# A change to a kernel

A Trainium2 kernel in raw Bass. Each change is traced through the code before it is run; then its result is given, and at the end why.

## The inputs

From the reference program:

~~~python
D_MODEL = 1024
BATCH = 1
SEQ = 256
DEPTH = 2
N_A = DEPTH // 2
N_B = DEPTH - N_A
D_FF = 2816
D_RNN = 1280
N_GATE_BLOCKS = 5
GATE_BW = D_RNN // N_GATE_BLOCKS
CONV_WIDTH = 4
LRU_C = 8.0
N_HEADS = 16
HEAD_DIM = D_MODEL // N_HEADS
DILATION_PAIRS = ((128, 1), (512, 4), (2048, 16))
N_GROUPS = len(DILATION_PAIRS)
DEEPNORM_ALPHA = float((2 * DEPTH) ** 0.25)
DEEPNORM_BETA = float((8 * DEPTH) ** -0.25)
LN_EPS = 1e-5
NEG_INF = -1e30
N_META = 16
CHUNK = 128
PAD = (-N_META) % CHUNK
RET_HEADS = 4
RET_DK = 48
RET_DV = 96
RET_QK = RET_HEADS * RET_DK
RET_W = RET_HEADS * RET_DV
POOL_WINDOWS = (2, 4, 8, 16)
POOL_GROUP = 64
POOL_W = len(POOL_WINDOWS) * POOL_GROUP
FOX_HEADS = 6
FOX_DH = 64
FOX_W = FOX_HEADS * FOX_DH
D_MIX = RET_W + POOL_W + FOX_W
IN_SPLITS = (RET_QK, RET_QK, RET_W, RET_W, POOL_W, FOX_W, FOX_W, FOX_W, FOX_HEADS)
D_IN = sum(IN_SPLITS)
D_FF_2 = -(-8 * D_MODEL // (3 * 256)) * 256
ROPE_BASE = 10000.0
NEG_INF_2 = -1e30
def setup_inputs(seed=0):
    out = dict(first_inputs(seed))
    for name, value in second_inputs(seed + 1).items():
        if name != "x":
            out[name + "_2"] = value
    return out
def setup_inputs(seed=0):
    import zlib
    import numpy as np
    out = dict(_drawn_inputs(seed))
    spreads = {}
    factors = {'rg_conv_b': 5.294,
     'rg_gate_b': 8.0,
     'ln_emb_g_2': 5.212,
     'ln_emb_b_2': 5.05,
     'ret_gn_g_2': 8.0,
     'ln1_g_2': 3.87,
     'ln1_b_2': 3.765,
     'ln2_g_2': 4.111,
     'ln2_b_2': 3.903}
    for name, (base, spread) in spreads.items():
        noise = np.random.default_rng([zlib.crc32(name.encode()), seed]).standard_normal(out[name].shape)
        drawn = base * np.exp(spread * noise) if base else spread * noise
        out[name] = __import__('jax').numpy.asarray(drawn.astype(out[name].dtype))
    for name, factor in factors.items():
        out[name] = (out[name] * factor).astype(out[name].dtype)
    return out
~~~

## The kernel

This version passes the check below. Parts that the changes do not touch are left out, as marked.

~~~python
import numpy as np
import concourse.bass as bass
from concourse import mybir
P = 128
D = 1024
KD = D // P
SEQ = 256
META = 16
TOK = SEQ + META
FF = 2816
KF = FF // P
HALF_F = KF // 2
RNN = 1280
KR = RNN // P
GATE_BLOCKS = 5
# ... lines 16 to 22 left out
HEADS = 16
GROUPS = 3
PAIRS = HEADS // 2
HD = 64
DILATIONS = ((128, 1), (512, 4), (2048, 16))
SCORES = P + SEQ
RET_HEADS, RET_DK, RET_DV = 4, 48, 96
# ... lines 30 to 32 left out
FOX_HEADS, FOX_W = 6, 384
LOGIT_ROW = RET_DV
LOGIT_ROWS = 2 * FOX_HEADS
# ... lines 36 to 38 left out
SLOTS = 4
# ... lines 40 to 42 left out
QT = (112, 96, 64)
QT_AT = (0, 112, 208)
KEY_COLS = tuple(TOK - a for a in QT_AT)
KEY_AT = (0, TOK, TOK + KEY_COLS[1])
KEYS_ALL = sum(KEY_COLS)
FOX_COLS = tuple(a + n for a, n in zip(QT_AT, QT))
FOX_AT = (0, FOX_COLS[0], FOX_COLS[0] + FOX_COLS[1])
FOX_SCORES = sum(FOX_COLS)
MIX_K = RET_HEADS + 2 + 3
MIX_ORDER = ([("gate", 0)] + [("rot", n) for n in range(4)] + [("vr", n) for n in range(3)] + [("k", 0), ("q", 0)]
             + [("v", n) for n in range(3)] + [("k", 1), ("q", 1), ("k", 2), ("q", 2), ("pool", 0), ("pool", 1)]
# ... lines 54 to 60 stand in the diff
C_CB = C_CW + CONV * KR
C_GB = C_CB + KR
C_LAM = C_GB + 2 * KR
C_GN = C_LAM + KR
C_PS = C_GN + LAYERS_2 * RET_HEADS
# ... lines 66 to 80 stand in the diff
        self.name, self.chunks, self.tiles, self.units = name, chunks, tiles, units
        self.cols = tiles * P
        self.n0 = self.u0 = 0
# ... lines 84 to 92 left out
    for st in s:
        st.n0, st.u0 = n, u
# ... lines 95 to 100 left out
def build(nc, x_in, meta_in, par_in, con_in, bias_in, con2_in, poolw_in, weights, out):
    fp32, fp32r = mybir.dt.float32, mybir.dt.float32r
    ALU, ACT = mybir.AluOpType, mybir.ActivationFunctionType
    AX = mybir.AxisListType
# ... lines 105 to 111 left out
    def place(name, free, dtype=fp32):
        t = nc.alloc_sbuf_tensor_at(name, [P, *free], dtype, offset=cursor[0])
        cursor[0] += -(-4 * int(np.prod(free)) // 32) * 32
        assert cursor[0] <= first + slab_bytes, name
        return t
# ... lines 117 to 129 left out
    h_hi, h_lo = h_split[:, 0], h_split[:, 1]
    con = place("con", [3 * P])
    ident, ones_d, ones_head = con[:, 0:P], con[:, P:2 * P], con[:, 2 * P:3 * P]
    par = place("par", [N_PAR])
    ab = place("ab", [N_LN * KD])
    eps = place("eps", [1])
    sums = place("sums", [2, TOK])
# ... lines 137 to 141 left out
    frow = place("frow", [2, TOK])
    sgate = place("sgate", [2, TOK])
# ... lines 144 to 163 left out
    con2 = place("con2", [N_B])
    poolw = place("poolw", [LAYERS_2, 2, P])
    gsb = place("gsb", [RET_HEADS, TOK])
    qf = place("qf", [3, TOK])
    kf = place("kf", [3, TOK])
    vf_tok = place("vf_tok", [3, FOX_W])
# ... lines 170 to 176 left out
    osb = place("osb", [RET_HEADS, TOK])
    vf_at = cursor[0]
    vf = place("vf", [3, TOK])
# ... lines 180 to 186 stand in the diff
    cursor[0] = r_at
    up = place("up", [2, POOL_PAD + TOK])
    w_a = place("w_a", [2, POOL_PAD + TOK])
    w_b = place("w_b", [2, POOL_PAD + TOK])
    std4 = place("std4", [TOK])
    cursor[0] = hhi_at + MIX_K * TOK * 4
    s_fox = place("s_fox", [3, FOX_SCORES])
    pT_fox = place("pT_fox", [2, KEYS_ALL])
    sel_r = place("sel_r", [FOX_HEADS * P], fp32r)
    assert cursor[0] <= hlo_at
    cursor[0] = hlo_at + MIX_K * TOK * 4
    c_parts = place("c_parts", [TOK], fp32r)
# ... lines 199 to 205 left out
    sqh = place("sqh", [RET_HEADS, TOK])
    cursor[0] = rot_in_at
    vr_tok = place("vr_tok", [3, RET_HEADS * RET_DV])
    assert cursor[0] <= rot_at
    psum = nc.psum_tensor("psum", [P, 8, 512], fp32)
    ps = psum.__enter__()
    sems = []
    def sem(name):
        s = nc.semaphore(name)
        sems.append(s)
        return s.__enter__()
# ... lines 217 to 226 left out
    acc_free = sem("acc_free")
# ... lines 228 to 276 left out
    scored = sem("scored")
    biased = sem("biased")
    nmax_done = sem("nmax_done")
# ... lines 280 to 282 left out
    pT_copied = sem("pT_copied")
    pv_done = sem("pv_done")
# ... lines 285 to 296 stand in the diff
    pool_hi = sem("pool_hi")
    pool_ready = sem("pool_ready")
    ret_s = sem("ret_s")
# ... lines 300 to 307 stand in the diff
    ret_rstd = sem("ret_rstd")
    ret_bc = sem("ret_bc")
    ret_norm = sem("ret_norm")
# ... lines 311 to 329 left out
    def ahead(st, i, j):
        cols = st.cols
        if isinstance(i, int) and SLOTS * i + j + AHEAD >= st.chunks:
            if st.next is None:
                return None
            cols = st.next.cols
# ... lines 336 to 350 left out
    for st in stages:
        x_of[st.name] = version[now]
        if st.name in norm_no:
# ... lines 354 to 356 left out
    token_starts = lambda T: [tok0(T) + min(t * P, T - P) for t in range(-(-T // P))]
    two_banks = lambda s: s % 2
# ... lines 359 to 365 stand in the diff
    two_parts = lambda st: st.name[:-1] in ("in", "out") and tokens[st.name] == SEQ
    part = lambda bank, n: ps[:, bank, SEQ * n:SEQ * (n + 1)]
# ... lines 368 to 371 left out
    def _(sp):
        def load(st, i, j, first=False):
# ... lines 374 to 376 left out
            sp.dma_start(raw[slot][:, 0:st.cols], weights[st.name][SLOTS * i + j]).then_inc(raw_landed[slot], 16)
        for st in stages:
            start = 0
            if st.n0 == 0:
                for j in range(SLOTS):
# ... lines 382 to 385 left out
                    if j == 1:
                        sp.dma_start(par[:, :], par_in).then_inc(par_landed, 16)
# ... lines 388 to 393 left out
            if st.name == "in3":
                sp.wait_ge(at_ready, PAIRS)
# ... lines 396 to 415 left out
    def _(pe):
        def products(slot, tile, hi, lo, bank, T, start, stop, rows=P):
# ... lines 418 to 427 left out
        def x_products(st, slot, k, bank):
            T = tokens[st.name]
# ... lines 430 to 432 left out
        def from_x(st, i, j, bank, behind, arriving=False):
            n, slot, _ = at(st, i, j)
            pe.wait_ge(acc_free, behind)
            pe.wait_ge(w_lo_done, n + 1)
            for k in range(KD):
                if arriving:
                    pe.wait_ge(x_ready, k + 1)
                last = x_products(st, slot, k, bank)
            last.then_inc(chunk_used, 1)
# ... lines 442 to 459 left out
        def from_h(st, i, j, tiles, ready=None, begun=None):
# ... lines 461 to 471 left out
        def h_products(st, i, j, k, start, stop):
            T = tokens[st.name]
# ... lines 474 to 476 left out
        def begin(st, j, k, first=0):
# ... lines 478 to 484 left out
        def shift(st, i, j):
            if isinstance(i, int) and i == 0 and j == (2 if st.chunks == 2 * KD else 1):
                T = tokens[st.name]
# ... lines 488 to 490 left out
        def ffn(f):
# ... lines 492 to 494 left out
            T = tokens[so.name]
# ... lines 496 to 592 left out
        def attention():
# ... lines 594 to 659 left out
            steps(pe, so.chunks, lambda i, j: from_h(so, i, j, KD, ready=lambda k: pe.wait_ge(at_ready, k + 1), begun=early))
        def hybrid(l):
            st = by_name[f"mix{l}"]
            pe.wait_ge(acc_free, st.u0)
            pe.wait_ge(con2_landed, 16 * (SLOTS + 1))
            f0 = FOX_HEADS * l
            def tile(s):
# ... lines 667 to 698 stand in the diff
                    for q in range(k, 3):
                        to, c = KEY_AT[k] + QT_AT[q] - QT_AT[k], FOX_AT[q] + QT_AT[k]
                        last = nc.tensor.transpose(ps[0:QT[k], 4, to:to + QT[q]], s_fox[0:QT[q], b, c:c + QT[k]],
                                                   con[0:QT[q], 0:QT[q]])
                last.then_inc(pT_done, 1)
            def by_values(o, v, col, weights_t):
                for k in range(3):
# ... lines 706 to 823 stand in the diff
                    pe.wait_ge(ret_ready, RET_HEADS * l + k + 1)
                elif k < RET_HEADS + 2:
                    pe.wait_ge(pool_ready, 2 * l + k - RET_HEADS + 1)
# ... lines 827 to 834 stand in the diff
            early = BEGIN_ORDER
            steps(pe, so.chunks, lambda i, j: from_h(so, i, j, MIX_K, ready=ready, begun=early))
        pe.wait_ge(zeros, 1)
        for _ in range(8):
            nc.tensor.matmul(acc(7, SEQ), sums[:, 0, 0:P], sums[:, 0, 0:SEQ], start=True, stop=True)
# ... lines 840 to 859 left out
    def _(act):
        own = [0]
        def link(ins):
            own[0] += 1
            ins.then_inc(act_step, 1)
            act.wait_ge(act_step, own[0])
        def round_chunk(n, slot, rnd, cols, count=1):
# ... lines 867 to 870 left out
        def next_chunk(st, i, j, count=1):
# ... lines 872 to 874 left out
        def round_ahead(st, i, j, count=1):
# ... lines 876 to 905 left out
        def ffn(f):
            st = by_name[f"in{f}"]
            T = tokens[st.name]
# ... lines 909 to 939 left out
        def square(st, i, j):
            T = tokens[st.name]
# ... lines 942 to 1074 left out
        def attention():
# ... lines 1076 to 1084 left out
            def exps(a):
                act.wait_ge(nmax_done, a + 1)
                b = a % 2
                nc.scalar.activation(s_at[:, b, :, 0:P], s_at[:, b, :, 0:P], ACT.Exp,
                                     bias=nmax[:, b, 0:1], accum_out=den[:, b, 0:1])
                nc.scalar.activation(s_at[:, b, :, P:], s_at[:, b, :, P:], ACT.Exp,
                                     bias=nmax[:, b, 1:2], accum_out=den[:, b, 1:2]).then_inc(probs, 1)
            def copy_transposed(a):
# ... lines 1093 to 1095 left out
                nc.scalar.activation(pT[:, a % 2, :], ps[:, 5, 0:SCORES], ACT.Copy).then_inc(pT_copied, 1)
            def round_output(hp):
                act.wait_ge(pv_done, 2 * hp + 2)
                nc.scalar.activation(h_hi[:, hp, 0:SEQ], acc(6 + hp % 2, SEQ), ACT.Copy).then_inc(at_hi, 1)
            for hp in range(PAIRS + 2):
# ... lines 1101 to 1117 left out
                if 1 <= hp <= PAIRS:
                    exps(b)
                if hp == PAIRS:
                    next_chunk(by_name["o"], 0, 1)
            squares(by_name["o"])
        def hybrid(l):
            st = by_name[f"mix{l}"]
# ... lines 1125 to 1140 stand in the diff
                elif kind == "vr":
                    dst = vr[:, n, :]
                elif kind == "k":
                    dst = kf[:, n, :]
                elif kind == "q":
                    dst, scale = qf[:, n, :], float(HD) ** -0.5
                elif kind == "v":
                    dst = vf[:, n, :]
                else:
                    if n == 0:
# ... lines 1151 to 1161 stand in the diff
                act.wait_ge(pT_done, HEADS + f0 + h + 1)
                if h >= 2:
                    act.wait_ge(pv_done, HEADS + f0 + h - 1)
                for k in range(3):
                    c = slice(KEY_AT[k], KEY_AT[k] + KEY_COLS[k])
                    last = nc.scalar.activation(pT_fox[0:QT[k], h % 2, c], ps[0:QT[k], 4, c], ACT.Copy)
                last.then_inc(pT_copied, 1)
# ... lines 1169 to 1224 stand in the diff
                    exps(5)
# ... lines 1226 to 1241 stand in the diff
            squares(by_name[f"mixo{l}"])
        start()
# ... lines 1244 to 1263 left out
    def _(dve):
        own = [0]
        def link(ins):
            own[0] += 1
            ins.then_inc(dve_step, 1)
            dve.wait_ge(dve_step, own[0])
        V = nc.vector
# ... lines 1271 to 1318 left out
        def ffn(fn):
            st = by_name[f"in{fn}"]
            T = tokens[st.name]
# ... lines 1322 to 1367 left out
        def add_tile(st, i, j, bank, chunks_used, scale):
            T = tokens[st.name]
# ... lines 1370 to 1413 left out
            def centre(k):
                mean = acc(4, T).unsqueeze(1).broadcast_to([P, 2, T])
                V.tensor_tensor(r[:, k:k + 2, t], r[:, k:k + 2, t], mean, ALU.subtract).then_inc(xc_done, 1)
# ... lines 1417 to 1577 left out
        def hybrid(l):
            st = by_name[f"mix{l}"]
            f0 = FOX_HEADS * l
            lr = slice(LOGIT_ROW, LOGIT_ROW + LOGIT_ROWS)
# ... lines 1582 to 1584 left out
            def cumulative_logits(part):
                e, s, s2, p = sgate[lr, 1, :], prod[lr, 0, :], prod[lr, 1, :], frow[lr, 0, :]
                if part == 0:
                    dve.wait_ge(fe_done, l + 1)
                if part < 6:
                    log1p(part, e, s, s2, p)
                    return
                if part == 7:
                    link(V.tensor_copy(c_parts[lr, :], frow[lr, 1, :]))
                    V.scalar_tensor_tensor(c_parts[lr, :], f(c_parts[lr, :]), con2[lr, B_LO:B_LO + 1], frow[lr, 1, :],
                                           ALU.mult, ALU.add).then_inc(c_done, 1)
                    return
                link(V.scalar_tensor_tensor(s, p, 1.0, s, ALU.add, ALU.mult))
                link(V.tensor_scalar(s2, sgate[lr, 0, :], 0.0, None, ALU.min))
                link(V.scalar_tensor_tensor(s, s, -2.0, s2, ALU.mult, ALU.add))
                link(V.tensor_tensor_scan(frow[lr, 1, :], con2[lr, B_ONE:B_ONE + TOK], s, 0.0, ALU.mult, ALU.add))
# ... lines 1601 to 1627 stand in the diff
                ins.then_inc(probs_ready, 1)
            def rest_of_output(hp):
                dve.wait_ge(at_hi, PAIRS + 3 * l + hp + 1)
                k = RET_HEADS + 2 + hp
                V.tensor_tensor(h_lo[:, k, :], acc(5, TOK), f(h_hi[:, k, :]), ALU.subtract).then_inc(at_ready, 1)
            def rotate(which):
                x1, x2 = rot_in[:, 2 * which, :], rot_in[:, 2 * which + 1, :]
                cos, sin = k2(B_COS, TOK), k2(B_SIN, TOK)
                dve.wait_ge(acc_free, mix_evicted(st, "rot", 2 * which + 1))
                for half, (p, q, op) in enumerate(((cos, sin, ALU.subtract), (sin, cos, ALU.add))):
                    V.tensor_tensor(rtmp[:, 0, :], x1, p, ALU.mult)
                    link(V.tensor_tensor(rtmp[:, 1, :], x2, q, ALU.mult))
                    ins = V.tensor_tensor(rot[:, 2 * which + half, :], rtmp[:, 0, :], rtmp[:, 1, :], op)
                    ins.then_inc(rot_done, 1)
                    dve.wait_ge(rot_done, 4 * l + 2 * which + half + 1)
            def pool(part):
                dve.wait_ge(acc_free, mix_evicted(st, "pool", 1))
# ... lines 1645 to 1647 left out
                if part == 1:
                    cnt = con2[:, B_CNT:B_CNT + 2 * TOK].rearrange("p (m t) -> p m t", m=2)
                    link(V.tensor_tensor(w_b[:, :, tok], w_b[:, :, tok], cnt, ALU.mult))
                    V.tensor_tensor(w_b[:, :, tok], w_b[:, :, tok], up[:, :, tok], ALU.subtract).then_inc(pool_done, 1)
# ... lines 1652 to 1655 left out
                link(V.tensor_tensor(w_b[:, 1, 15:end], w_a[:, 1, 15:end], w_a[:, 1, 7:end - 8], ALU.add))
# ... lines 1657 to 1660 left out
                dve.wait_ge(dve_step, own[0])
# ... lines 1662 to 1682 stand in the diff
                dve.wait_ge(ret_norm, n + 1)
                dve.wait_ge(silu2, 2 * l + (2 if h == 3 else 1))
                link(V.tensor_tensor(osb[hd, h, :], osb[hd, h, :], gsb[hd, h, :], ALU.mult))
                V.tensor_copy(h_hi[hd, h, :], osb[hd, h, :]).then_inc(ret_hi, 1)
                dve.wait_ge(ret_hi, n + 1)
                V.tensor_tensor(h_lo[hd, h, :], osb[hd, h, :], f(h_hi[hd, h, :]), ALU.subtract).then_inc(ret_ready, 1)
            def rest_of_pool(m):
                dve.wait_ge(pool_hi, 2 * l + m + 1)
                V.scalar_tensor_tensor(h_lo[:, RET_HEADS + m, :], acc(2 + m, TOK),
                                       par[:, C_PS + 2 * l + m:C_PS + 2 * l + m + 1], f(h_hi[:, RET_HEADS + m, :]),
                                       ALU.mult, ALU.subtract).then_inc(pool_ready, 1)
# ... lines 1694 to 1699 stand in the diff
                    cumulative_logits(1)
                if s == 4:
# ... lines 1702 to 1710 left out
                    decay(1)
                if s == 8:
# ... lines 1713 to 1761 stand in the diff
            rest_of_output(2)
# ... lines 1763 to 1789 left out
def constants():
# ... lines 1791 to 1797 left out
    bias = np.full((P, GROUPS, SCORES), far, np.float32)
    for g, (window, dilation) in enumerate(DILATIONS):
        seen = (dist >= 0) & (dist <= window) & (dist % dilation == 0)
        b = np.where(seen, -dist, far)
        bias[:, g, :P] = b[:P, :P]
# ... lines 1803 to 1810 stand in the diff
    c2[:, B_ONE:B_ONE + TOK] = 1.0
    pos = np.arange(TOK, dtype=np.float32)
    freq = np.float32(10000.0) ** (-np.arange(HALF_DK, dtype=np.float32) / np.float32(HALF_DK))
    ang = (freq[:, None] * pos[None, :]).astype(np.float32)
    for h in range(RET_HEADS):
        c2[32 * h:32 * h + HALF_DK, B_COS:B_COS + TOK] = np.cos(ang)
        c2[32 * h:32 * h + HALF_DK, B_SIN:B_SIN + TOK] = np.sin(ang)
# ... lines 1818 to 1828 left out
    for n, w in enumerate(POOL_WINDOWS):
        rows = slice(64 * (n % 2), 64 * (n % 2) + 64)
# ... lines 1831 to 1839 left out
def hybrid_columns(w):
    parts = np.split(w, np.cumsum([192, 192, 384, 384, 256, 384, 384, 384]), axis=1)
    q, k, v, g, u, qf, kf, vf, logits = parts
# ... lines 1843 to 1854 left out
    columns = {"gate": g.reshape(D, RET_HEADS * P), "rot": rot, "vr": v, "pool": u, "q": qf, "k": kf, "v": vf}
# ... lines 1856 to 1875 left out
    gate = a["rg_gate_w"][0].reshape(2, GATE_BLOCKS, 2, P, 2, P)
    gate = gate.transpose(1, 3, 0, 4, 2, 5).reshape(GATE_BLOCKS, P, 8 * P)
    parts = {"u": chunks(u_cols), "gate": gate, "y": chunks(y_cols)}
# ... lines 1879 to 1892 left out
    par = np.zeros((P, N_PAR), f32)
# ... lines 1894 to 1907 left out
    con, bias, con2 = constants()
# ... lines 1909 to 1919 left out
~~~

## The check

Each version is built for the chip and then run in the instruction-level simulator with its race detector on. The run must end, and the outputs must be finite and agree with the reference within bounds. A version can fail by a data race, a semaphore race, a deadlock, NaN or inf, wrong values, a read of memory that it has not written, or a refusal by the build. The simulator fills memory that was never written with NaN and refuses most reads of bytes that still belong to an earlier tile.

## Change 1, to the kernel above

~~~diff
--- before.py
+++ after.py
@@ -54,7 +54,8 @@
              + [("gate", n) for n in range(1, 4)])
 MIX_SLOT = {t: s for s, t in enumerate(MIX_ORDER)}
 WIN_TILES = len(MIX_ORDER)
-BEGIN_ORDER = (6, 4, 5, 7, 0, 1, 2)
+BEGIN_ORDER = (6, 7, 4, 5, 0, 1, 2)
+RET_ORDER = (2, 3, 0, 1)
 N_LN = 11
 C_G, C_B = 0, N_LN * KD
 C_CW = 2 * N_LN * KD
@@ -66,15 +67,14 @@
 C_BF = C_PS + LAYERS_2 * 2
 N_PAR = C_BF + LAYERS_2
 B_EXP = 0
-B_SEL = B_EXP + RET_HEADS * P
+B_SEL = B_EXP + P
 B_ONE = B_SEL + FOX_HEADS * P
 B_COS = B_ONE + TOK
 B_SIN = B_COS + TOK
 B_DEC = B_SIN + TOK
 B_MASK = B_DEC + RET_HEADS * KEYS_ALL
 B_CNT = B_MASK + FOX_SCORES
-B_HEAD = B_CNT + 2 * TOK
-B_LO = B_HEAD + RET_HEADS * RET_HEADS
+B_LO = B_CNT + 2 * TOK
 N_B = B_LO + 1
 class Stage:
     def __init__(self, name, chunks, tiles, units):
@@ -180,7 +180,7 @@
     nmax_f = place("nmax_f", [2, 3])
     den_f = place("den_f", [2, 3])
     rden_f = place("rden_f", [2, 3])
-    msqx = place("msqx", [2, 3])
+    v_sum = place("v_sum", [3, RET_HEADS])
     assert cursor[0] <= hhi_at
     cursor[0] = vf_at
     vr = place("vr", [3, TOK])
@@ -285,12 +285,14 @@
     at_hi = sem("at_hi")
     at_ready = sem("at_ready")
     fx_done = sem("fx_done")
+    den_one = sem("den_one")
     fe_done = sem("fe_done")
     c_done = sem("c_done")
     sel_done = sem("sel_done")
     vt2_done = sem("vt2_done")
     vt2_copied = sem("vt2_copied")
     rot_done = sem("rot_done")
+    vr_centred = sem("vr_centred")
     up_zero = sem("up_zero")
     pool_done = sem("pool_done")
     pool_mm = sem("pool_mm")
@@ -300,8 +302,6 @@
     ret_d = sem("ret_d")
     ret_o = sem("ret_o")
     ret_osb = sem("ret_osb")
-    ret_mean = sem("ret_mean")
-    ret_xc = sem("ret_xc")
     ret_sq = sem("ret_sq")
     ret_var = sem("ret_var")
     ret_std = sem("ret_std")
@@ -359,7 +359,8 @@
     mix_evicted = lambda st, kind, n: st.u0 + MIX_SLOT[kind, n] + 1
     decayed = lambda h: s_fox[:, h, 0:KEYS_ALL] if h < 2 else pT_fox[:, h - 2, :]
     out_bank = (4, 5, 6, 7)
-    spread_bank = (6, 7, 6, 7)
+    mix_bank = lambda s: s if s < 4 else s % 2
+    carry_rows = slice(HD, P)
     norm_stages = [x[0] for x in norms if x[0] != "emb"]
     behind_norm = {a.next.name for a in stages if a.name in norm_no and a.next}
     acc = lambda bank, T: ps[:, bank, 0:T]
@@ -667,32 +668,40 @@
                 if s == 0:
                     first_chunks(st)
                 if s >= FIRST:
-                    from_x(st, s // SLOTS, s % SLOTS, two_banks(s), st.u0 + s - 1)
+                    from_x(st, s // SLOTS, s % SLOTS, mix_bank(s), st.u0 + max(0, s - (3 if s < 6 else 1)))
             def token_tiles(t):
                 return slice(QT_AT[t], QT_AT[t] + QT[t])
-            def fox_scores(h):
-                rows = slice(HD * (h % 2), HD * (h % 2 + 1))
-                pe.wait_ge(acc_free, mix_evicted(st, "q", h // 2))
-                if h == 0:
+            def fox_scores(pair):
+                heads = (2 * pair, 2 * pair + 1)
+                pe.wait_ge(acc_free, mix_evicted(st, "q", pair))
+                if pair == 0:
                     pe.wait_ge(c_done, l + 1)
                     pe.wait_ge(sel_done, l + 1)
-                    pe.wait_ge(vt2_copied, 2 * l + 1)
-                if h == 2:
-                    pe.wait_ge(vt2_copied, 2 * l + 2)
-                if h:
-                    pe.wait_ge(biased, HEADS + f0 + h)
-                b = 2
-                for q, (bank, c) in enumerate(((b, 0), (b, FOX_AT[1]), (b + 1, 0))):
-                    n = FOX_COLS[q]
-                    o = ps[0:QT[q], bank, c:c + n]
-                    nc.tensor.matmul(o, qf[rows, h // 2, token_tiles(q)], kf[rows, h // 2, 0:n], start=True, stop=False)
-                    parts = slice(LOGIT_ROW, LOGIT_ROW + LOGIT_ROWS)
-                    last = nc.tensor.matmul(o, sel_r[parts, h * P:h * P + QT[q]], c_parts[parts, 0:n], start=False, stop=True)
-                last.then_inc(scored, 1)
+                    pe.wait_ge(vr_centred, l + 1)
+                    pe.wait_ge(ret_sq, RET_HEADS * l + 2)
+                if pair == 1:
+                    pe.wait_ge(vt2_copied, l + 1)
+                if pair:
+                    pe.wait_ge(biased, HEADS + f0 + 2 * pair)
+                def out(h, q):
+                    bank = (2 if h % 2 == 0 else 6) + q // 2
+                    c = FOX_AT[1] if q == 1 else 0
+                    return ps[0:QT[q], bank, c:c + FOX_COLS[q]]
+                for q in range(3):
+                    for h in heads:
+                        rows = slice(HD * (h % 2), HD * (h % 2 + 1))
+                        nc.tensor.matmul(out(h, q), qf[rows, pair, token_tiles(q)], kf[rows, pair, 0:FOX_COLS[q]],
+                                         start=True, stop=False, skip_group_check=True)
+                for q in range(3):
+                    for h in heads:
+                        ins = nc.tensor.matmul(out(h, q), sel_r[carry_rows, h * P:h * P + QT[q]], c_parts[carry_rows, 0:FOX_COLS[q]],
+                                               start=False, stop=True, skip_group_check=True)
+                        if q == 2:
+                            ins.then_inc(scored, 1)
             def fox_transposed(h):
                 pe.wait_ge(probs_ready, HEADS + f0 + h + 1)
                 if h == 0:
-                    pe.wait_ge(ret_xc, RET_HEADS * l + 1)
+                    pe.wait_ge(vt2_copied, l + 1)
                 pe.wait_ge(pT_copied, HEADS + f0 + h)
                 b = h % 3
                 for k in range(3):
@@ -706,118 +715,102 @@
                     last = nc.tensor.matmul(o[:, QT_AT[k]:TOK], v[0:QT[k], k, col],
                                             weights_t[0:QT[k], KEY_AT[k]:KEY_AT[k] + KEY_COLS[k]], start=k == 0, stop=k == 2)
                 return last
-            def fox_values(h):
-                o = ps[HD * (h % 2):HD * (h % 2 + 1), 5, :]
-                pe.wait_ge(vt2_copied, 2 * l + 2)
-                pe.wait_ge(pT_copied, HEADS + f0 + h + 1)
-                pe.wait_ge(at_ready, PAIRS + 3 * l + h // 2)
-                by_values(o, vf_tok, slice(HD * h, HD * (h + 1)), pT_fox[:, h % 2, :]).then_inc(pv_done, 1)
+            def fox_values(pair):
+                heads = (2 * pair, 2 * pair + 1)
+                if pair == 0:
+                    pe.wait_ge(ret_norm, RET_HEADS * (l + 1))
+                pe.wait_ge(pT_copied, HEADS + f0 + 2 * pair + 2)
+                pe.wait_ge(at_ready, PAIRS + 3 * l + pair)
+                for k in range(3):
+                    for h in heads:
+                        e = h % 2
+                        ins = nc.tensor.matmul(ps[HD * e:HD * (e + 1), 5, QT_AT[k]:TOK], vf_tok[0:QT[k], k, HD * h:HD * (h + 1)],
+                                               pT_fox[0:QT[k], e, KEY_AT[k]:KEY_AT[k] + KEY_COLS[k]],
+                                               start=k == 0, stop=k == 2, skip_group_check=True)
+                        if k == 2:
+                            ins.then_inc(pv_done, 1)
             def transposes(src, tiles, dst_bank):
                 for t in range(3):
                     for m in range(tiles):
                         last = nc.tensor.transpose(ps[0:QT[t], dst_bank[t][0], dst_bank[t][1] + m * P:dst_bank[t][1] + (m + 1) * P],
                                                    src[:, m, token_tiles(t)], ident)
                 return last
-            def ret_scores(pair):
-                if pair[0] == 0:
-                    pe.wait_ge(rot_done, 4 * (l + 1))
+            def ret_scores():
+                pe.wait_ge(rot_done, 4 * (l + 1))
                 for k in range(3):
                     for half in range(2):
-                        for h in pair:
+                        for h in range(RET_HEADS):
                             rows = slice(32 * h, 32 * h + 32)
-                            o = ps[0:QT[k], score_bank[h], KEY_AT[k]:KEY_AT[k] + KEY_COLS[k]]
+                            o = ps[0:QT[k], out_bank[h], KEY_AT[k]:KEY_AT[k] + KEY_COLS[k]]
                             ins = nc.tensor.matmul(o, rot[rows, 2 + half, token_tiles(k)], rot[rows, half, QT_AT[k]:TOK],
                                                    start=half == 0, stop=half == 1)
                             if k == 2 and half == 1:
                                 ins.then_inc(ret_s, 1)
             def ret_values(h):
-                pe.wait_ge(vt2_copied, 2 * l + 1)
+                pe.wait_ge(vr_centred, l + 1)
                 pe.wait_ge(ret_d, RET_HEADS * (l + 1))
                 o = ps[0:RET_DV, out_bank[h], :]
                 by_values(o, vr_tok, slice(RET_DV * h, RET_DV * (h + 1)), decayed(h)).then_inc(ret_o, 1)
-            def ret_means(h):
-                pe.wait_ge(ret_osb, RET_HEADS * l + h + 1)
-                nc.tensor.matmul(ps[0:RET_DV, out_bank[h], 0:TOK], ones_head[0:RET_DV, 0:RET_DV], osb[0:RET_DV, h, :],
-                                 start=True, stop=True).then_inc(ret_mean, 1)
-            def ret_variance(h):
-                pe.wait_ge(ret_sq, RET_HEADS * l + h + 1)
-                if h == 0:
-                    pe.wait_ge(ret_xc, RET_HEADS * l + 3)
-                heads = con2[0:RET_DV, B_HEAD + RET_HEADS * h:B_HEAD + RET_HEADS * (h + 1)]
-                nc.tensor.matmul(ps[0:RET_HEADS, 6, 0:TOK], heads, sqh[0:RET_DV, h, :],
-                                 start=h == 0, stop=h == RET_HEADS - 1).then_inc(ret_var, 1)
+            def ret_variance():
+                pe.wait_ge(ret_sq, RET_HEADS * (l + 1))
+                for h in range(RET_HEADS):
+                    ins = nc.tensor.matmul(ps[32 * h:32 * h + 32, 5, 0:TOK], ones_head[0:RET_DV, 0:32], sqh[0:RET_DV, h, :],
+                                           start=True, stop=True, skip_group_check=True)
+                ins.then_inc(ret_var, 1)
             def ret_spread(h):
                 pe.wait_ge(ret_rstd, l + 1)
-                if h >= 2:
-                    pe.wait_ge(ret_norm, RET_HEADS * l + h - 1)
-                nc.tensor.matmul(ps[0:RET_DV, spread_bank[h], 0:TOK], con2[0:RET_HEADS, B_EXP + h * P:B_EXP + h * P + RET_DV],
-                                 std4[0:RET_HEADS, :], start=True, stop=True).then_inc(ret_bc, 1)
+                if h:
+                    pe.wait_ge(ret_norm, RET_HEADS * l + h)
+                nc.tensor.matmul(ps[0:RET_DV, 5, 0:TOK], con2[32 * h:32 * h + 1, B_EXP:B_EXP + RET_DV],
+                                 std4[32 * h:32 * h + 1, :], start=True, stop=True).then_inc(ret_bc, 1)
             def pool_products():
                 pe.wait_ge(pool_done, l + 1)
                 pe.wait_ge(biased, HEADS + f0 + FOX_HEADS)
                 for m in range(2):
                     last = nc.tensor.matmul(acc(2 + m, TOK), poolw[:, l, m, :], w_b[:, m, POOL_PAD:], start=True, stop=True)
                 last.then_inc(pool_mm, 1)
-            score_bank = (6, 7, 4, 5)
             for s in range(WIN_TILES):
                 tile(s)
                 if s == 6:
-                    ret_scores((0, 1))
-                if s == 7:
-                    ret_scores((2, 3))
+                    ret_scores()
                 if s == 8:
                     pe.wait_ge(acc_free, mix_evicted(st, "vr", 2))
                     pe.wait_ge(ret_d, RET_HEADS * l + 1)
-                    transposes(vr, 3, ((2, 0), (3, 0), (6, 0))).then_inc(vt2_done, 1)
-                if s == 9:
-                    ret_values(0)
-                    ret_values(1)
+                    transposes(vr, 3, ((2, 0), (3, 0), (4, 0))).then_inc(vt2_done, 1)
                 if s == 10:
-                    ret_values(2)
-                    ret_values(3)
-                    ret_means(0)
-                    ret_means(1)
+                    for h in RET_ORDER:
+                        ret_values(h)
+                if s == 11:
                     fox_scores(0)
-                if s == 11:
-                    ret_means(2)
-                    ret_means(3)
                 if s == 12:
+                    ret_variance()
+                if s == 13:
+                    pe.wait_ge(acc_free, mix_evicted(st, "v", 2))
+                    pe.wait_ge(biased, HEADS + f0 + 1)
+                    transposes(vf, 3, ((2, 0), (3, 0), (4, 0))).then_inc(vt2_done, 1)
+                if s == 14:
+                    ret_spread(0)
+                if s == 15:
+                    fox_transposed(0)
                     fox_scores(1)
-                if s == 13:
-                    for h in range(RET_HEADS):
-                        ret_variance(h)
-                    fox_transposed(0)
-                if s == 14:
-                    pe.wait_ge(acc_free, mix_evicted(st, "v", 2))
-                    pe.wait_ge(biased, HEADS + f0 + 2)
-                    pe.wait_ge(ret_xc, RET_HEADS * l + 2)
-                    transposes(vf, 3, ((2, 0), (3, 0), (5, 0))).then_inc(vt2_done, 1)
-                if s == 15:
+                    ret_spread(1)
+                if s == 16:
                     fox_transposed(1)
+                    ret_spread(2)
+                if s == 17:
                     fox_scores(2)
-                if s == 16:
+                    ret_spread(3)
+                if s == 18:
                     fox_values(0)
-                    fox_scores(3)
-                if s == 17:
-                    fox_values(1)
-                    ret_spread(0)
-                    ret_spread(1)
-                    fox_scores(4)
-                if s == 18:
                     fox_transposed(2)
-                    fox_scores(5)
                 if s == 19:
                     fox_transposed(3)
-                    fox_values(2)
-                    ret_spread(2)
-                    ret_spread(3)
                 if s == 20:
+                    fox_values(1)
                     fox_transposed(4)
-                    fox_values(3)
-                    pool_products()
                 if s == 21:
                     fox_transposed(5)
-                    fox_values(4)
+                    pool_products()
             so = by_name[f"mixo{l}"]
             def ready(k):
                 if k < RET_HEADS:
@@ -827,8 +820,8 @@
                 else:
                     pe.wait_ge(at_ready, PAIRS + 3 * l + k - (RET_HEADS + 2) + 1)
             for n, k in enumerate(BEGIN_ORDER):
-                if n == 3:
-                    fox_values(5)
+                if n == 2:
+                    fox_values(2)
                 ready(k)
                 for j in range(2):
                     begin(so, j, k, BEGIN_ORDER[0])
@@ -1125,16 +1118,11 @@
             f0 = FOX_HEADS * l
             lr = slice(LOGIT_ROW, LOGIT_ROW + LOGIT_ROWS)
             def tile(s):
-                src = acc(two_banks(s), TOK)
+                src = acc(mix_bank(s), TOK)
                 act.wait_ge(chunk_used, st.n0 + s + 1)
                 kind, n = MIX_ORDER[s]
                 scale = 1.0
                 if kind == "gate":
-                    if n == 0:
-                        bf = par[lr, C_BF + l:C_BF + l + 1]
-                        nc.scalar.activation(sgate[lr, 0, :], ps[lr, two_banks(s), 0:TOK], ACT.Identity, bias=bf).then_inc(fx_done, 1)
-                        link(nc.scalar.activation(sgate[lr, 1, :], ps[lr, two_banks(s), 0:TOK], ACT.Abs, bias=bf))
-                        nc.scalar.activation(sgate[lr, 1, :], sgate[lr, 1, :], ACT.Exp, scale=-1.0).then_inc(fe_done, 1)
                     dst = gsb[:, n, :]
                 elif kind == "rot":
                     dst = rot_in[:, n, :]
@@ -1151,11 +1139,19 @@
                         act.wait_ge(up_zero, l + 1)
                     dst = up[:, n, POOL_PAD:]
                 nc.scalar.activation(dst, src, ACT.Copy, scale=scale).then_inc(acc_free, 1)
+            def forget_logits():
+                act.wait_ge(acc_free, mix_evicted(st, "gate", 0))
+                bf = par[lr, C_BF + l:C_BF + l + 1]
+                nc.scalar.activation(sgate[lr, 0, :], gsb[lr, 0, :], ACT.Identity, bias=bf).then_inc(fx_done, 1)
+                link(nc.scalar.activation(sgate[lr, 1, :], gsb[lr, 0, :], ACT.Abs, bias=bf))
+                nc.scalar.activation(sgate[lr, 1, :], sgate[lr, 1, :], ACT.Exp, scale=-1.0).then_inc(fe_done, 1)
             def exps(h):
                 act.wait_ge(nmax_done, HEADS + f0 + h + 1)
                 b = h % 2
+                if h == 0:
+                    act.wait_ge(den_one, l + 1)
                 for q, (c, n, m) in enumerate(zip(FOX_AT, FOX_COLS, QT)):
-                    last = nc.scalar.activation(s_fox[0:m, h % 3, c:c + n], s_fox[0:m, h % 3, c:c + n], ACT.Exp,
+                    last = nc.scalar.activation(s_fox[0:m, h % 3, c:c + n], s_fox[0:m, h % 3, c:c + n], ACT.Exp, scale=-1.0,
                                                 bias=nmax_f[0:m, b, q:q + 1], accum_out=den_f[0:m, b, q:q + 1])
                 last.then_inc(probs, 1)
             def copy_transposed(h):
@@ -1169,56 +1165,44 @@
             def round_output(hp):
                 act.wait_ge(pv_done, HEADS + f0 + 2 * hp + 2)
                 nc.scalar.activation(h_hi[:, RET_HEADS + 2 + hp, :], acc(5, TOK), ACT.Copy).then_inc(at_hi, 1)
-            def copy_values(n, dst, banks):
+            def copy_values():
                 cols = FOX_W
-                act.wait_ge(vt2_done, 2 * l + n + 1)
+                act.wait_ge(vt2_done, 2 * l + 2)
                 for t in range(3):
-                    last = nc.scalar.activation(dst[0:QT[t], t, 0:cols], ps[0:QT[t], banks[t], 0:cols], ACT.Copy)
+                    last = nc.scalar.activation(vf_tok[0:QT[t], t, 0:cols], ps[0:QT[t], 2 + t, 0:cols], ACT.Copy)
                 last.then_inc(vt2_copied, 1)
             hd = slice(0, RET_DV)
-            def copy_output(h):
-                act.wait_ge(ret_o, RET_HEADS * l + h + 1)
+            def copy_output(n, h):
+                act.wait_ge(ret_o, RET_HEADS * l + n + 1)
                 nc.scalar.activation(osb[hd, h, :], ps[hd, out_bank[h], 0:TOK], ACT.Copy).then_inc(ret_osb, 1)
-            def square_output(h):
-                act.wait_ge(ret_xc, RET_HEADS * l + h + 1)
-                nc.scalar.activation(sqh[hd, h, :], osb[hd, h, :], ACT.Square).then_inc(ret_sq, 1)
+                nc.scalar.activation(sqh[hd, h, :], ps[hd, out_bank[h], 0:TOK], ACT.Square).then_inc(ret_sq, 1)
             for s in range(WIN_TILES):
                 round_ahead(st, s // SLOTS, s % SLOTS)
+                if s == 2:
+                    forget_logits()
                 if s == 4:
-                    nc.scalar.activation(sel_r[lr, :], con2[lr, B_SEL:B_SEL + FOX_HEADS * P], ACT.Copy).then_inc(sel_done, 1)
-                if s == 9:
-                    act.wait_ge(rot_done, 4 * (l + 1))
-                    copy_values(0, vr_tok, (2, 3, 6))
-                if s == 10:
-                    copy_output(0)
-                    copy_output(1)
+                    nc.scalar.activation(sel_r[carry_rows, :], con2[carry_rows, B_SEL:B_SEL + FOX_HEADS * P],
+                                         ACT.Copy).then_inc(sel_done, 1)
                 if s == 11:
-                    copy_output(2)
-                    copy_output(3)
-                if s == 12:
-                    square_output(0)
-                    square_output(1)
+                    for n, h in enumerate(RET_ORDER):
+                        copy_output(n, h)
+                if s == 13:
+                    act.wait_ge(ret_var, l + 1)
+                    nc.scalar.activation(std4[:, :], ps[:, 5, 0:TOK], ACT.Sqrt, bias=eps[:, 0:1]).then_inc(ret_std, 1)
                     exps(0)
-                if s == 13:
-                    square_output(2)
-                    square_output(3)
                 if s == 14:
+                    exps(1)
+                    copy_values()
+                if s == 16:
                     copy_transposed(0)
-                    exps(1)
-                if s == 15:
-                    copy_values(1, vf_tok, (2, 3, 5))
-                    act.wait_ge(ret_var, RET_HEADS * (l + 1))
-                    nc.scalar.activation(std4[0:RET_HEADS, :], ps[0:RET_HEADS, 6, 0:TOK], ACT.Sqrt,
-                                         bias=eps[0:RET_HEADS, 0:1]).then_inc(ret_std, 1)
-                if s == 16:
+                if s == 17:
                     copy_transposed(1)
-                if s == 17:
                     exps(2)
                 if s == 18:
                     exps(3)
-                    round_output(0)
                 if s == 19:
                     copy_transposed(2)
+                    round_output(0)
                     exps(4)
                 if s == 20:
                     copy_transposed(3)
@@ -1226,16 +1210,16 @@
                 if s == 21:
                     copy_transposed(4)
                     round_output(1)
-                    act.wait_ge(pool_mm, l + 1)
-                    for m in range(2):
-                        nc.scalar.activation(h_hi[:, RET_HEADS + m, :], acc(2 + m, TOK), ACT.Copy,
-                                             scale=par[:, C_PS + 2 * l + m:C_PS + 2 * l + m + 1]).then_inc(pool_hi, 1)
                     act.wait_ge(acc_free, mix_evicted(st, "gate", 2))
                     nc.scalar.activation(gsb[:, 0:3, :], gsb[:, 0:3, :], ACT.Silu).then_inc(silu2, 1)
                 tile(s)
             act.wait_ge(acc_free, mix_evicted(st, "gate", 3))
             nc.scalar.activation(gsb[:, 3, :], gsb[:, 3, :], ACT.Silu).then_inc(silu2, 1)
             copy_transposed(5)
+            act.wait_ge(pool_mm, l + 1)
+            for m in range(2):
+                nc.scalar.activation(h_hi[:, RET_HEADS + m, :], acc(2 + m, TOK), ACT.Copy,
+                                     scale=par[:, C_PS + 2 * l + m:C_PS + 2 * l + m + 1]).then_inc(pool_hi, 1)
             next_chunk(by_name[f"mixo{l}"], 0, 0)
             round_output(2)
             next_chunk(by_name[f"mixo{l}"], 0, 1)
@@ -1601,27 +1585,24 @@
             def mask_max(h):
                 b = h % 2
                 n_all = HEADS + f0 + h
-                bank = 2
+                bank = 2 if b == 0 else 6
                 dve.wait_ge(scored, n_all + 1)
                 if h < 2:
-                    dve.wait_ge(ret_o, RET_HEADS * l + h + 1)
+                    dve.wait_ge(ret_o, RET_HEADS * (l + 1))
                 if h >= 3:
                     dve.wait_ge(pT_done, n_all - 2)
                 for q, at in enumerate(((bank, 0), (bank, FOX_AT[1]), (bank + 1, 0))):
                     c, n, m = FOX_AT[q], FOX_COLS[q], QT[q]
                     ins = V.tensor_tensor_reduce(s_fox[0:m, h % 3, c:c + n], ps[0:m, at[0], at[1]:at[1] + n],
-                                          con2[0:m, B_MASK + c:B_MASK + c + n], 1.0, -1e30, ALU.add, ALU.max, msqx[0:m, b, q:q+1])
+                                                 con2[0:m, B_MASK + c:B_MASK + c + n], -1.0, 3e38, ALU.add, ALU.min,
+                                                 nmax_f[0:m, b, q:q + 1])
                 ins.then_inc(biased, 1)
                 dve.wait_ge(biased, n_all + 1)
-                for q, (c, n, m) in enumerate(zip(FOX_AT, FOX_COLS, QT)):
-                    ins = V.tensor_reduce(nmax_f[0:m, b, q:q + 1], s_fox[0:m, h % 3, c:c + n], AX.X, ALU.max, negate=True)
-                ins.then_inc(nmax_done, 1)
+                dve.sem_inc(nmax_done, 1)
             def normalise(h):
                 b = h % 2
                 dve.wait_ge(probs, HEADS + f0 + h + 1)
-                for q in range(3):
-                    ins = V.reciprocal(rden_f[0:QT[q], b, q:q + 1], den_f[0:QT[q], b, q:q + 1])
-                link(ins)
+                link(V.reciprocal(rden_f[:, b, :], den_f[:, b, :]))
                 for q, (c, n, m) in enumerate(zip(FOX_AT, FOX_COLS, QT)):
                     s = s_fox[0:m, h % 3, c:c + n]
                     ins = V.tensor_scalar(s, s, rden_f[0:m, b, q:q + 1], None, ALU.mult)
@@ -1662,21 +1643,30 @@
             def decay(h):
                 dve.wait_ge(ret_s, RET_HEADS * l + h + 1)
                 c = B_DEC + h * KEYS_ALL
-                bank = (6, 7, 4, 5)[h]
+                bank = out_bank[h]
                 for k in range(3):
                     at = slice(KEY_AT[k], KEY_AT[k] + KEY_COLS[k])
                     ins = V.tensor_tensor(decayed(h)[0:QT[k], at], ps[0:QT[k], bank, at],
                                           k2(c, KEYS_ALL)[0:QT[k], at], ALU.mult)
                 ins.then_inc(ret_d, 1)
             hd = slice(0, RET_DV)
-            def centre(h):
-                dve.wait_ge(ret_mean, RET_HEADS * l + h + 1)
-                V.tensor_tensor(osb[hd, h, :], osb[hd, h, :], ps[hd, out_bank[h], 0:TOK], ALU.subtract).then_inc(ret_xc, 1)
+            def centre_values():
+                dve.wait_ge(vt2_done, 2 * l + 1)
+                by_head = lambda tile: tile.rearrange("p (h d) -> p h d", h=RET_HEADS)
+                for t in range(3):
+                    ins = V.tensor_reduce(v_sum[0:QT[t], t, :], by_head(ps[0:QT[t], 2 + t, 0:FOX_W]), AX.X, ALU.add, negate=True)
+                link(ins)
+                for t in range(3):
+                    n = QT[t]
+                    less = v_sum[0:n, t, :].unsqueeze(2).broadcast_to([n, RET_HEADS, RET_DV])
+                    ins = V.scalar_tensor_tensor(by_head(vr_tok[0:n, t, :]), less, 1.0 / RET_DV, by_head(ps[0:n, 2 + t, 0:FOX_W]),
+                                                 ALU.mult, ALU.add)
+                ins.then_inc(vr_centred, 1)
             def norm_output(h):
                 n = RET_HEADS * l + h
                 dve.wait_ge(ret_bc, n + 1)
                 c = C_GN + n
-                V.scalar_tensor_tensor(osb[hd, h, :], osb[hd, h, :], par[hd, c:c + 1], ps[hd, spread_bank[h], 0:TOK],
+                V.scalar_tensor_tensor(osb[hd, h, :], osb[hd, h, :], par[hd, c:c + 1], ps[hd, 5, 0:TOK],
                                        ALU.mult, ALU.mult).then_inc(ret_norm, 1)
             def gated(h):
                 n = RET_HEADS * l + h
@@ -1694,6 +1684,8 @@
             for s in range(WIN_TILES):
                 rest(s)
                 if s == 2:
+                    V.memset(f(c_parts[carry_rows, :]), 0.0)
+                    V.memset(den_f[:, :, :], 1.0).then_inc(den_one, 1)
                     cumulative_logits(0)
                 if s == 3:
                     rotate(0)
@@ -1713,49 +1705,46 @@
                     decay(2)
                     decay(3)
                 if s == 9:
+                    centre_values()
+                if s == 10:
                     cumulative_logits(6)
-                if s == 10:
                     cumulative_logits(7)
-                if s == 11:
-                    centre(0)
-                    centre(1)
+                if s == 12:
                     mask_max(0)
-                if s == 12:
-                    centre(2)
-                    centre(3)
-                    normalise(0)
                 if s == 13:
                     mask_max(1)
                 if s == 14:
+                    dve.wait_ge(ret_std, l + 1)
+                    V.reciprocal(std4[:, :], std4[:, :]).then_inc(ret_rstd, 1)
+                    normalise(0)
+                if s == 15:
+                    norm_output(0)
+                    normalise(1)
                     dve.wait_ge(ax_done, KD * (x_of[st.name] + 1))
                     V.memset(up[:, :, 0:POOL_PAD], 0.0).then_inc(up_zero, 1)
-                    normalise(1)
                 if s == 16:
+                    norm_output(1)
                     mask_max(2)
-                    dve.wait_ge(ret_std, l + 1)
-                    V.reciprocal(std4[0:RET_HEADS, :], std4[0:RET_HEADS, :]).then_inc(ret_rstd, 1)
                 if s == 17:
+                    norm_output(2)
                     mask_max(3)
+                if s == 18:
+                    norm_output(3)
                     normalise(2)
-                if s == 18:
                     mask_max(4)
+                if s == 19:
+                    normalise(3)
+                    mask_max(5)
                     rest_of_output(0)
-                    normalise(3)
-                    norm_output(0)
-                    norm_output(1)
-                if s == 19:
-                    mask_max(5)
-                    normalise(4)
                     pool(0)
                 if s == 20:
+                    normalise(4)
                     pool(1)
+                if s == 21:
                     normalise(5)
-                    norm_output(2)
-                    norm_output(3)
-                if s == 21:
                     rest_of_output(1)
-                    rest_of_pool(0)
-                    rest_of_pool(1)
+            for m in range(2):
+                rest_of_pool(m)
             for h in range(RET_HEADS):
                 gated(h)
             rest_of_chunk(*ahead(by_name[f"mixo{l}"], 0, 0))
@@ -1803,8 +1792,7 @@
         bias[:, g, P:] = b[P:]
     c2 = np.zeros((P, N_B), np.float32)
     for h in range(RET_HEADS):
-        c2[h, B_EXP + h * P:B_EXP + (h + 1) * P] = 1.0
-        c2[:RET_DV, B_HEAD + RET_HEADS * h + h] = 1.0 / RET_DV
+        c2[32 * h, B_EXP:B_EXP + P] = 1.0
     for h in range(FOX_HEADS):
         c2[[LOGIT_ROW + h, LOGIT_ROW + FOX_HEADS + h], B_SEL + h * P:B_SEL + (h + 1) * P] = -1.0
         c2[LOGIT_ROW + FOX_HEADS + h, B_LO] = -1.0
~~~

### Trace

1. The hunks in order.
- `BEGIN_ORDER` reordered; new `RET_ORDER = (2, 3, 0, 1)`.
- `B_EXP` shrinks to `P` columns, `B_HEAD` goes.
- `msqx` [2,3] becomes `v_sum` [3,4].
- Semaphores `den_one`, `vr_centred` added; `ret_mean`, `ret_xc` removed.
- `mix_bank` (tiles 0..3 in banks 0..3, then `s % 2`); `carry_rows` = 64..127.
- PE: `fox_scores` by pair into banks 2,3 and 6,7; `fox_values` by pair into bank 5; `ret_scores` into banks 4..7; variance and spread into bank 5; transposes into banks 2,3,4; new schedule.
- ACT: `forget_logits` reads `gsb`; `exps` with `scale=-1.0`; `copy_output` also squares; `std4` on 128 partitions; pool copy moved behind the loop.
- DVE: `mask_max` negates and takes the minimum; `centre_values`; memsets of `c_parts` and `den_f`; new schedule.
- Constants: `B_EXP` ones at partitions `32*h`.

2. `from_x` waits. s=2,3 wait `st.u0 + 0`, the same value as the wait at the head of `hybrid`. s=4 (bank 0) waits u0+1, tile 0 evicted; s=5 waits u0+2; s=6 (bank 0) waits u0+5, tile 4 evicted. The vr transposes into banks 2,3 at s=8 wait `mix_evicted(st, "vr", 2)` = u0+8, past tiles 2 and 3. `FIRST` and `first_chunks` are left out.

3. Bank 4 at s=8. `ret_scores` puts head 0 there; the transposes wait `ret_d >= 4l+1`, given by `decay(0)`, which reads bank 4. `ret_values(2)` then waits `vr_centred` and `ret_d >= 4(l+1)`, so banks 4..7 are read out before being overwritten. `centre_values` reads banks 2,3,4 behind `vt2_done >= 2l+1`; the counts are 1 (vr) and 2 (vf) for l=0.

4. Do the score banks collide with `copy_output`? `ret_o` and `ret_sq` count heads in order 2,3,0,1. `fox_scores(0)` writes banks 2,3,6,7 and waits `ret_sq >= 4l+2`: the squares of heads 2 and 3, banks 6 and 7. `ret_variance` writes bank 5 behind `ret_sq >= 4(l+1)`. The vf transposes at s=13 follow that wait on the PE sequencer, which frees bank 4, and `biased >= HEADS+f0+1` frees banks 2,3. Pair 1 waits `vt2_copied` and `biased >= HEADS+f0+2`; pair 2 waits `+4`. Each overwrite has its wait.

5. Accumulation in `fox_scores`. For head 0, q=0 writes bank 2, columns 0..111, partitions 0..111, `start=True`. q=1 writes bank 2, columns 112..319, partitions 0..95, `start=True`. Only after that come the `start=False` carry matmuls. The Trainium skill, "PSUM — Partial Sum Buffer", states that a first matmul clears the written bits of the whole bank on the quadrants it writes, and that a matmul without the flag overwrites where the bit is clear. q=1 clears quadrants 0..2 of bank 2. The carry matmul of q=0 then overwrites q·k on partitions 0..95, columns 0..111, and adds only on 96..111. The old code finished each q before starting the next. `skip_group_check=True` appears to turn off the group check. Banks 2 and 6 both suffer, for all six heads: the first 96 queries lose q·k, giving finite wrong values if the run gets that far.

6. `fox_values`: heads use partitions 0..63 and 64..127 of bank 5, different quadrants, so each `start=True` at k=0 leaves the other group alone. `ret_variance` writes four quadrants with start and stop. Both are sound on the bits. Its stationary is `ones_head[0:96, 0:32]`, where the old variance used `1.0 / RET_DV`. The old `ret_means` used `ones_head[0:96,0:96]` for a mean, which agrees with 1/96; the filling lines are left out.

7. Bank 5 chain. Variance, ACT sqrt (`ret_var`), DVE reciprocal (`ret_std`), `ret_spread(0)` (`ret_rstd`), `norm_output(0)` (`ret_bc`), spread(h) behind `ret_norm >= 4l+h`, `fox_values(0)` behind `ret_norm >= 4(l+1)`. Later pairs wait `at_ready`, which follows `at_hi`. `norm_output` rewrites `osb`; the `ret_osb` copy precedes the square on ACT, and `ret_sq` leads through that chain. ScalarE's queue is strict FIFO.

8. The `c_parts` memset. `V.memset(f(c_parts[carry_rows, :]), 0.0)` writes an fp32r tensor through `f(...)`, an fp32 view by its use elsewhere, and the carry matmul reads partitions 64..127 as fp32r. Every other writer of fp32r operands writes under the fp32r name and uses `f` only to read. On whether a build refuses an fp32-typed producer of an fp32r matmul operand, the Trainium skill does not say; this stays open. The memset carries no increment, but `den_one` comes from the next DVE instruction and many `link` waits lie before part 7 rewrites rows 96..107. `c_parts` lies at `hlo_at + MIX_K*TOK*4`, and `sel_r` beyond `hhi_at`. Part 7 formerly first wrote it at s=10; the memset is at s=2. Which earlier readers of those bytes are ordered by `rest(s)` is in lines left out.

9. `den_f` memset. For l=1 the earlier accessors include ACT `accum_out` and the DVE reciprocal of layer 0, both waited on through `probs` and `link`. `exps(0)` waits `den_one`. The reciprocal over all 128 partitions reads written ones on unused rows. `exps(2)` rewrites `den_f[b=0]` behind `nmax_done` of head 2 (DVE s=16), after the linked reciprocal at s=14. `mask_max(4)` rewrites `nmax_f[0]` after `normalise(2)` waited `probs`; `mask_max(5)` after `normalise(3)`. These close.

10. `forget_logits` waits `acc_free >= u0+1`, the copy of tile 0 into `gsb[:, 0]`, on 128 partitions. `dve.sem_inc(nmax_done, 1)` follows the wait on `biased`. Sign: s' = −(s+mask), min s' = −max, exp(−s' − max) is correct provided the scale is applied before the reduction.

11. Deadlock walk. ACT s=11 needs `ret_o` from PE s=10, which needs DVE s=9 and PE s=8. ACT s=13 needs PE s=12 and DVE s=12. PE s=14 needs DVE s=14, which needs ACT s=13. ACT s=14 needs PE s=13. PE s=15: `fox_transposed(0)` needs `normalise(0)` and `vt2_copied`; `ret_spread(1)` needs DVE s=15. PE s=17 needs `mask_max(3)` and `norm_output(2)` at DVE s=17. PE s=18 needs ACT s=17 and DVE s=18. `fox_transposed(2)` follows `fox_values(0)`; `copy_transposed(2)` waits `pv_done >= HEADS+f0+1`. That increment belongs to head 0, the only reader of what `copy_transposed(0)` wrote to `pT_fox[:, 0]`. No cycle appears. Tile 16 waits `up_zero` from DVE s=15, which is reachable.

12. Row tiles. `ret_scores` uses four row tiles in four banks, including start partition 96, as before. In `fox_scores` head 0 uses rows 0..63 into bank 2 and its carry matmul rows 64..127 into the same bank: different row tiles with no semaphore between them. The old code had rows 0..63 followed by rows 96..107 in one bank, but with a different tile size. A bank-conflict report is possible here. `ret_spread` changes row tile into bank 5 behind `ret_norm`, which orders it.

13. Weighing. The cleared bits of step 5 are certain on every schedule, and the simulator follows those bits. A build refusal of the memset (step 8) or a row-tile conflict (step 12) would come earlier, but neither is established by the printed lines. The forecast is wrong finite values from the lost q·k scores in banks 2 and 6.

Verdict before the run: it gives wrong values (chance of passing: 4 in 100).

### Result

The version failed with a data race.

~~~text
PsumBankConflict: PSUM bank conflict (core 0): PE WRITE(psum) and the earlier PE WRITE(psum) both use PSUM bank 2, partitions 0-31, and nothing orders them: the earlier instruction is PE instruction #7058 and engine PE is only synchronized with PE instructions through #7025. PSUM collision: two Tensor Engine matmuls from different row tiles (stationary operands at SBUF partitions 0 and 64, tiling mode 64x128) write the same PSUM bank quadrant (partitions 0-95 and 0-111) without ordering. The PE array runs different row tiles of one tiling mode concurrently; on trn2 this is NRT error 1004 (PSUM_COLLISION) at 4 or more fp32 columns per matmul and silently wrong sums at 1-2 columns.
Prior Instruction I-6605 :  PE Matmult out=[dt.float32@psum_set+1136:[[4096, 96], [1, 208]]] in=[dt.float32@kf_99_set:[[816, 64], [1, 208]], dt.float32@qf_98_set+112:[[816, 64], [1, 96]]] start_tensor_calc=True stop_tensor_calc=False tile_size=(64, 128) tile_position=(0, 0) 
Current Instruction I-6609 :  PE Matmult out=[dt.float32@psum_set+1024:[[4096, 112], [1, 112]]] in=[dt.float32r@c_parts_119_set+17408:[[272, 64], [1, 112]], dt.float32r@sel_r_118_set+49152:[[768, 64], [1, 112]]] start_tensor_calc=False stop_tensor_calc=True tile_size=(64, 128) tile_position=(64, 0) 
~~~

## Trying a fix

Step 12 found it: I-6605 writes head 0's q=1 scores from `kf`, `qf` at partition 0 and I-6609 its q=0 carry from partition 64, both mode 64x128, bank 2. `carry_rows` set it off; rows 96 to 107 leave that mode. Finishing each q first meets step 5's cleared bits.

~~~diff
--- before.py
+++ after.py
@@ -361,5 +361,5 @@
     out_bank = (4, 5, 6, 7)
     mix_bank = lambda s: s if s < 4 else s % 2
-    carry_rows = slice(HD, P)
+    carry_rows = slice(LOGIT_ROW, LOGIT_ROW + LOGIT_ROWS)
     norm_stages = [x[0] for x in norms if x[0] != "emb"]
     behind_norm = {a.next.name for a in stages if a.name in norm_no and a.next}
@@ -692,9 +692,8 @@
                         rows = slice(HD * (h % 2), HD * (h % 2 + 1))
                         nc.tensor.matmul(out(h, q), qf[rows, pair, token_tiles(q)], kf[rows, pair, 0:FOX_COLS[q]],
-                                         start=True, stop=False, skip_group_check=True)
-                for q in range(3):
+                                         start=True, stop=False)
                     for h in heads:
                         ins = nc.tensor.matmul(out(h, q), sel_r[carry_rows, h * P:h * P + QT[q]], c_parts[carry_rows, 0:FOX_COLS[q]],
-                                               start=False, stop=True, skip_group_check=True)
+                                               start=False, stop=True)
                         if q == 2:
                             ins.then_inc(scored, 1)
@@ -1685,5 +1684,4 @@
                 rest(s)
                 if s == 2:
-                    V.memset(f(c_parts[carry_rows, :]), 0.0)
                     V.memset(den_f[:, :, :], 1.0).then_inc(den_one, 1)
                     cumulative_logits(0)
~~~

The 12-row carry has the tile shape that the passing kernel used behind 64-row scores. Each q now adds its carry before the next `start=True` clears bank 2 or 6, and the group check is on again. Part 7 writes all twelve `c_parts` rows, so the memset goes. The paired heads stay. Faults later in the schedule may have been hidden: the earlier write of `std4`, the bank 5 chain, the minimum in `mask_max`. A pass is more likely than not. Chance of passing: 66 in 100.

The patched version passed the check.

The run confirms that the collision is gone and that the twelve-row carry brings no new report in the simulator; the patched version was not run on a chip. It cures the fault. Three hunks ran together, so the new q order and the dropped memset are not proven alone. It gives up the 64-row carry and the order with all q·k products first, but keeps the paired heads.

## Why change 1 failed

The rule is in the message and in the Trainium skill, "PSUM — Partial Sum Buffer": different row tiles of one tiling mode may not write one bank quadrant at once. The passing kernel's 12-row carry starts at partition 96, where no 64-row tile fits, so it is in another tiling mode than the 64-row scores and outside this rule.

The page reports error 1004 on trn2 for such a collision at 4 or more columns. Three matmuls stand between the named pair in the loop order; whether the two overlap in time on a chip is not run. Step 5's fault is real by the same page, but its wrong values are not run.

The trace in hindsight. Step 12 found the pair, then stopped at "A bank-conflict report is possible here." It noted that the old code had "a different tile size" but did not work out the new one. `carry_rows = slice(HD, P)` is 64 rows, the same height as `rows`, and the message gives one tiling mode, 64x128, for the pair; one tiling mode is part of the condition stated on the PSUM page that step 5 cites.

Step 13 is false in "neither is established by the printed lines": both loops of `fox_scores` are printed, with no wait between them. The pair is met at the first carry matmul, before any output is compared, so it ranks above step 5's wrong values.

Step 11 is false in "Tile 16 waits `up_zero`": in `MIX_ORDER` tile 16 is `("q", 2)`, and `("pool", 0)`, whose copy has that wait, is tile 17. The increment still comes from DVE s=15, so the walk ends the same way.

Step 8's doubt about a build refusal is closed for this memset alone: the failing version was built with it and ran as far as the carry. The patched version no longer has that memset.

To carry over. When a change alters the partition range of a matmul's operands, list for each PSUM bank the start partition and row count of every matmul writing it. Two of the same tile size from different start partitions that write the same quadrant must be ordered by a wait or an explicit drain, write separate banks, be given the same start partition, or be put in different tiling modes as the patch did, and the race detector reports such a pair, if nothing orders it, before any wrong value is compared.
